# A change to a kernel

A Trainium2 kernel in raw Bass. Each change is traced through the code before it is run; then its result is given, and at the end why.

## The inputs

From the reference program:

~~~python
D_MODEL = 2048
BATCH = 1
SEQ = 512
DEPTH = 1
DEC_BATCH = 8
DEC_SEQ = 8
PAST_LEN = 4096
PAGE_SIZE = 128
MIX_WIDTH = D_MODEL
GLA_WIDTH = MIX_WIDTH // 2
SSD_WIDTH = MIX_WIDTH - GLA_WIDTH
GLA_HEADS = 4
GLA_HEAD_V = GLA_WIDTH // GLA_HEADS
GLA_HEAD_K = GLA_HEAD_V // 2
GLA_KDIM = GLA_HEADS * GLA_HEAD_K
GLA_LOWRANK = 16
GLA_GATE_NORMALIZER = 16.0
SSD_HEADDIM = 64
SSD_HEADS = SSD_WIDTH // SSD_HEADDIM
SSD_STATE = 128
SSD_GROUPS = 2
SSD_HPG = SSD_HEADS // SSD_GROUPS
SSD_CONV = 4
SSD_CONV_CH = SSD_WIDTH + 2 * SSD_GROUPS * SSD_STATE
FFN_DIM = 5632
FFN_CONV = 3
CHUNK = 64
EPS = 1e-6
IN_SIZES = (GLA_KDIM, GLA_KDIM, GLA_WIDTH, GLA_WIDTH, GLA_LOWRANK,
            SSD_WIDTH, SSD_CONV_CH, SSD_HEADS)
IN_COLS = sum(IN_SIZES)
kernel_name = "hymba_gla_ssd_convffn_step"
~~~

The reference program's inputs, by name, type and shape:

~~~text
x_prompt: float32 [1, 512, 2048]
x_sample: float32 [8, 8, 2048]
state_gla: float32 [1, 8, 4, 128, 256]
state_ssd: float32 [1, 8, 16, 64, 128]
state_ssd_conv: float32 [1, 8, 3, 1536]
state_ffn_conv: float32 [1, 8, 2, 11264]
norm_mix_pre: float32 [1, 2048]
norm_mix_post: float32 [1, 2048]
norm_ffn_pre: float32 [1, 2048]
norm_ffn_post: float32 [1, 2048]
w_in: float32 [1, 2048, 5664]
gla_w_gate2: float32 [1, 16, 512]
gla_b_gate: float32 [1, 512]
gla_norm: float32 [1, 256]
ssd_conv_w: float32 [1, 4, 1536]
ssd_conv_b: float32 [1, 1536]
ssd_dt_bias: float32 [1, 16]
ssd_A_log: float32 [1, 16]
ssd_D: float32 [1, 16]
ssd_norm: float32 [1, 1024]
w_out: float32 [1, 2048, 2048]
ffn_w_in: float32 [1, 2048, 11264]
ffn_conv_w: float32 [1, 3, 11264]
ffn_conv_b: float32 [1, 11264]
ffn_w_out: float32 [1, 5632, 2048]
~~~

## The kernel

This version passes the check below. Parts that the changes do not touch are left out, as marked.

~~~python
from contextlib import ExitStack
import numpy as np
import concourse.bass as bass
from concourse import mybir
F32 = mybir.dt.float32
F32R = mybir.dt.float32r
U8 = mybir.dt.uint8
ALU = mybir.AluOpType
ACT = mybir.ActivationFunctionType
P = 128
D = 2048
SEQ, BATCHES, DEC = 512, 8, 8
SMP = BATCHES * DEC
T = SEQ + SMP
KT = D // P
GH, GK, GV = 4, 128, 256
RANK = 16
SH, SD, SN, SG = 16, 64, 128, 2
SC = 4
F = 5632
FT = F // P
# ... lines 22 to 26 left out
HALF = T // 2
LEVELS = [CH >> (i + 1) for i in range(7)]
PAIR_TILES, PAIR_UNITS = 2, 4
IN_PAIRS = 22
OUT_PAIRS = KT // 2
OUT_UNIT0 = 2 + IN_PAIRS * PAIR_UNITS
OUT_TILE0 = 1 + IN_PAIRS * PAIR_TILES
FFN_UNIT0 = OUT_UNIT0 + OUT_PAIRS * PAIR_UNITS
BLOCKS = FT // 2
RING = 4
KP = KT // 2
UP_UNITS = KP // 2
STD = 4
# ... lines 40 to 51 left out
STD_FREES = (1, 5, 10, 12)
# ... lines 53 to 55 left out
BESIDE = 32
Z_N, Q_N, K_N, G_N, V_N, G2_N = 0, 8, 12, 16, 18, 26
GAP_TR, GAP_STEP, GAP_SMP, GAP_YNORM = 0, 5, 21, 31
# ... lines 59 to 70 left out
VE_ADDS = (3, 7, 10, 11, 14, 15)
# ... lines 72 to 78 left out
def build(nc, xT, weights, vecs, ident_d, masks_d, gate2, sconv_in, fconv_in, fvec_d, gla_in,
# ... lines 80 to 84 left out
    with ExitStack() as ctx:
        def sb(name, shape, dt=F32):
            return ctx.enter_context(nc.sbuf_tensor(name, shape, dt))
        def sem(name):
            return ctx.enter_context(nc.semaphore(name))
        raw = sb("raw", [P, 2, 8, P])
        sb("w_apart", [P, 16])
        w_hi = sb("w_hi", [P, RING, 8, P], F32R)
        w_lo = sb("w_lo", [P, RING, 8, P], F32R)
# ... lines 94 to 102 left out
        ident = sb("ident", [P, P])
        ones = sb("ones", [P, P])
# ... lines 105 to 108 left out
        rstd = sb("rstd", [P, T])
# ... lines 110 to 124 left out
        with nc.sbuf_tensor("tail", [P, 4736], F32) as tail:
# ... lines 126 to 130 left out
        psum_proj = ctx.enter_context(nc.psum_tensor("psum_proj", [P, 4, 512], F32))
        work = ctx.enter_context(nc.psum_tensor("psum_work", [P, 4, 512], F32))
        def V(name, j=0, rows=P):
            return vec[0:rows, COL[name] + j:COL[name] + j + 1]
        def A(off, n, rows=P):
            return arena[0:rows, off:off + n]
        def TL(off, n, rows=P):
# ... lines 138 to 149 left out
        S = TL(3712, 1024).rearrange("p (h v) -> p h v", h=GH)
# ... lines 151 to 189 left out
        def mix(d):
            return x_flat[:, 8 + d if d < 8 else 16 + d]
# ... lines 192 to 195 left out
        sq = [TL(2304, 576), TL(2880, 576)]
        sqsum = TL(3456, 576)
        rows_13, rows_14, rows_15 = smalls[:, 320:896], smalls[:, 1472:2048], TL(4032, 576)
        def xres(kt):
            return A(9216 + 576 * kt, 576) if kt < 13 else (rows_13, rows_14, rows_15)[kt - 13]
# ... lines 201 to 203 left out
        def h_of(kt):
            at = 0 if kt % 2 else 576
            return h_pair(kt // 2)[:, at:at + 576]
        def x_std(kt, low):
            if kt < 2:
                return w_third[:, T * (2 * kt + low):T * (2 * kt + low + 1)]
            slot = 2 * kt - 4 if kt < 6 else 2 * kt + 4 if kt < 12 else 2 * kt - 16
            return ops_a[:, T * (slot + low):T * (slot + low + 1)]
# ... lines 212 to 239 left out
        def g_at(slot, n=1):
            ops, at = (ops_a, 1152 * slot) if slot < 16 else (ops_b, 9216 + 1152 * (slot - 16))
            return ops[:, at:at + 1152 * n].rearrange("p (n h t) -> p n h t", h=2, t=T)
        def g_landing(slot, n=1):
# ... lines 244 to 254 left out
        hi_ready, lo_ready = sem("hi_ready"), sem("lo_ready")
        units_done = sem("units_done")
        taken = sem("taken")
# ... lines 258 to 260 left out
        h_m, y_m, added_p, added_v, ysq_sum = (sem(n) for n in ("h_m", "y_m", "added_p", "added_v", "ysq_sum"))
# ... lines 262 to 264 left out
        small_mm, small_out, sq_free, hsq_mm, ysq_mm = (sem(n) for n in (
            "small_mm", "small_out", "sq_free", "hsq_mm", "ysq_mm"))
        f_st, fo_st, tile_mm = (sem(n) for n in ("f_st", "fo_st", "tile_mm"))
# ... lines 268 to 270 left out
        rstd_ready = sem("rstd_ready")
# ... lines 272 to 293 left out
        hs_out = [sem("hs_out0"), sem("hs_out1")]
        sm_ready, hs_mm, hs_ready = sem("sm_ready"), sem("hs_mm"), sem("hs_ready")
        z_in, zsilu, yz, ysq_r, ysum, yroot, ymix, yhi = (sem(n) for n in (
            "z_in", "zsilu", "yz", "ysq_r", "ysum", "yroot", "ymix", "yhi"))
        sconv_st = sem("sconv_st")
        block_in = [sem("block_in%d" % i) for i in range(4)]
        squared, msum_mm, mroot = (sem(n) for n in ("squared", "msum_mm", "mroot"))
        h_st, ffn_in, st_hi = (sem(n) for n in ("h_st", "ffn_in", "st_hi"))
        f_tap0, f_padout, f_taps, f_silu, f_prod = (sem(n) for n in (
            "f_tap0", "f_padout", "f_taps", "f_silu", "f_prod"))
        x_sum, op_high, op_low = (sem(n) for n in ("x_sum", "op_high", "op_low"))
        ws_ready, whs_ready, wl_ready = (sem(n) for n in ("ws_ready", "whs_ready", "wl_ready"))
        p1_out, g_st = sem("p1_out"), sem("g_st")
        h_back, y_st = sem("h_back"), sem("y_st")
        block = ctx.enter_context(nc.Block())
        def gla_hi(kt, n=1):
            return gla_ops[:, 12 + kt:12 + kt + n] if kt < 4 else gla_ops[:, kt - 4:kt - 4 + n]
        def gla_lo(kt, n=1):
            return gla_ops[:, 4 + kt:4 + kt + n]
        def s0_landed(b):
            return (hs_in[b % 2], 16 * (2 * BATCHES // 2 + 1)) if b in (4, 5) else (s0_in[b % 2], 16 * (b // 2 - b // 6 + 1))
        def halves(ap):
            return ap.rearrange("p (n t) -> p n t", n=2)
        def proj(ring):
            return psum_proj[:, 2 * ring:2 * ring + 2, 0:HALF]
        def pair_of_banks(ring):
            return psum_proj[:, 2 * ring:2 * ring + 2, :] if ring < 2 else work[:, 2 * ring - 4:2 * ring - 2, :]
        def bank(n):
            return psum_proj[:, n % 8, 0:HALF] if n % 8 < 4 else work[:, n % 8 - 4, 0:HALF]
        def down_ring(m):
            return pair_of_banks(m % 4)
        def down_end(m):
            c, d = m // KT, m % KT
# ... lines 327 to 344 stand in the diff
        def cut(ap, n):
# ... lines 346 to 351 stand in the diff
            sp.dma_start(xin[0], xT[0]).then_inc(x_in[0], 16)
            sp.dma_start(raw[:, 0], weights[0]).then_inc(raw_in[0], 16)
            sp.dma_start(xin[1], xT[1]).then_inc(x_in[1], 16)
# ... lines 355 to 357 left out
            def weights_in(start, stop):
                with sp.Fori(start, stop) as i:
                    for j in range(2):
                        sp.wait_ge(lo_ready, 2 * i + j - 1)
# ... lines 362 to 367 left out
            for i in range(4):
                a, z = 2 * i, 2 * i + 2
                sp.wait_ge(*((x_read, i + 1) if i < 3 else (units_done, OUT_UNIT0 - 2)))
# ... lines 371 to 375 left out
            for unit in range(W_UNIT0 + 2, DOWN_UNIT0 + 2):
                sp.wait_ge(lo_ready, unit - 1)
                sp.wait_ge(wl_ready, unit - 1 - W_UNIT0)
                sp.dma_start(raw[:, unit % 2], weights[unit]).then_inc(raw_in[unit % 2], 16)
            weights_in((DOWN_UNIT0 + 2) // 2, UNITS // 2)
        @block.gpsimd
        def _(pool):
            def weight_lo(unit, slot, r):
                pool.wait_ge(hi_ready, unit + 1)
                nc.gpsimd.tensor_tensor(w_lo[:, slot], raw[:, r], w_hi[:, slot].bitcast(F32),
                                        ALU.subtract).then_inc(lo_ready, 1)
            weight_lo(0, 0, 0)
            weight_lo(1, 1, 1)
            def weights_lo(start, stop):
                with pool.Fori(start, stop) as i:
                    for j in range(4):
                        weight_lo(4 * i + 2 + j, (2 + j) % 4, j % 2)
            at_ynorm, at_h = (GAP_YNORM // 2 + N_TILE0 + 2) // 2, (FFN_UNIT0 + 4 - 2) // 4
            weights_lo(0, at_ynorm)
            for j in range(2):
                weight_lo(4 * at_ynorm + 2 + j, 2 + j, j)
            for j in range(4):
                pool.wait_ge(yhi, j + 1)
                nc.gpsimd.tensor_tensor(XC[:, j], XC[:, j], yh[:, j], ALU.subtract).then_inc(ylo, 1)
# ... lines 400 to 419 stand in the diff
                                            ALU.add).then_inc(ysq_sum, 1)
            pool.wait_ge(h_back, 16)
            for n in range(2):
                for kt in range(KT):
                    if kt not in VE_ADDS:
                        pool.wait_ge(y_m, KT * n + kt + 1)
                        a = cut(acc[:, kt], n)
                        nc.gpsimd.tensor_tensor(a, a, cut(x_hi[:, kt ^ 1].bitcast(F32), n), ALU.add).then_inc(added_p, 1)
        @block.scalar
        def _(act):
            def weight_hi(unit, half_unit, slot, r, wait=True):
                act.wait_ge(raw_in[r], 16 * half_unit + 16)
                if wait:
                    act.wait_ge(units_done, unit - 3)
                nc.scalar.activation(w_hi[:, slot], raw[:, r], ACT.Copy).then_inc(hi_ready, 1)
# ... lines 435 to 439 left out
            def root(out, psum, scale, done):
                nc.scalar.activation(halves(out), psum, ACT.Sqrt, bias=V("eps"), scale=scale).then_inc(done, 1)
            act.dma_start(vec[:], vecs).then_inc(vec_in, 16)
            act.dma_start(ident[:], ident_d).then_inc(const_in, 16)
# ... lines 444 to 466 left out
            for n in range(XBC_TILES):
# ... lines 468 to 477 left out
                nc.scalar.activation(conv_t[n % 2][:, 0:CONVW], q[:, 0:CONVW], ACT.Identity,
                                     bias=V("conv_b", n), scale=V("conv_w", 4 * n)).then_inc(tap0, 1)
# ... lines 480 to 494 left out
            def exp_of_rows(out, n):
                rows = work[:, 0:2, :].rearrange("p a (i u t) -> p (a i) u t", u=2, t=n)
# ... lines 497 to 703 left out
            def late(d):
# ... lines 705 to 726 left out
                if d == L + 6:
                    for h in range(GH):
                        act.wait_ge(gy, h + 1)
                        nc.scalar.activation(gla_hi(2 * h, 2), oT[:, 2 * h:2 * h + 2, :], ACT.Copy).then_inc(ghi, 1)
            for d in range(KT):
                weight_hi(OUT_UNIT0 + 4 + d, OUT_UNIT0 // 2 + 2 + d // 2, (2 + d) % 4, d % 2)
                late(d)
            act.wait_ge(mix_in, 4)
            for c in range(3):
                act.dma_start(A(9216 + 2304 * c, 2304), xT[c]).then_inc(block_in[c], 16)
            for j, to in enumerate((A(9216 + 3 * 2304, T), rows_13, rows_14, rows_15)):
                if j == 3:
                    act.wait_ge(gla_p_out, 16)
                    act.wait_ge(sconv_st, 16)
# ... lines 741 to 747 stand in the diff
                        act.wait_ge(sq_free, 4 * i + j + 8 * c + 1)
                        nc.scalar.activation(sq[j % 2], mix_of(c, i, j).rearrange("p o t -> p (o t)"),
                                             ACT.Square).then_inc(squared, 1)
                        if j == 1:
                            two_hi(4 * i + OUT_UNIT0 + 6 + d0, 2 * i + OUT_UNIT0 // 2 + 3 + d0 // 2, 0)
            def hi_std(n):
                unit = FFN_UNIT0 + n
                weight_hi(unit, unit // 2, (2 + n) % 4, n % 2)
            def hi_a(w):
# ... lines 757 to 793 stand in the diff
                nc.scalar.activation(x_ops(j, 0)[:, 0:a], h_pair(j)[:, 0:a], ACT.Copy)
                nc.scalar.activation(x_ops(j, 0)[:, a:], x_sums(j)[:, a:], ACT.Copy).then_inc(op_high, 1)
            def p1_copy(g):
                act.wait_ge(tile_mm, up_mm(g) + 1)
                if g > STD:
                    act.wait_ge(taken, up_taken(g) - 1)
                nc.scalar.activation(part0, bank(7 * (g - STD)), ACT.Copy).then_inc(p1_out, 1)
# ... lines 801 to 803 left out
            def states_in(c):
# ... lines 805 to 807 left out
                nc.scalar.activation(smp[:, :, :, 0:FC - 1],
                                     fstate[:, 32 * c:32 * c + 32].rearrange("p (j b t) -> p j b t", j=2, b=BATCHES),
                                     ACT.Copy).then_inc(f_st, 1)
            def tap_zero(c, j):
                act.wait_ge(taken, up_taken(c) + 5 + j if c >= STD else STD_TAKEN0 + 2 * c + 1 + j)
# ... lines 813 to 816 left out
                nc.scalar.activation(ftap[j][:, 0:FCONVW], fpad[j][:, 0:FCONVW], ACT.Identity,
                                     bias=fvec[:, t + 3:t + 4], scale=fvec[:, t:t + 1]).then_inc(f_tap0, 1)
            def new_states(c):
                o = fout[:, 36 * c:36 * c + 36].rearrange("p (j n) -> p j n", j=2)
                nc.scalar.activation(o[:, :, 0:FC - 1], fpads[:, :, SEQ:SEQ + FC - 1], ACT.Copy)
                nc.scalar.activation(samples(o[:, :, FC - 1:]), smp[:, :, :, DEC:], ACT.Copy).then_inc(f_padout, 1)
# ... lines 823 to 841 left out
            def hi_down(v):
                unit = DOWN_UNIT0 + v
# ... lines 844 to 938 left out
            last = FT - 1
# ... lines 940 to 973 left out
            def root_of_tokens(n):
# ... lines 975 to 977 left out
                nc.scalar.activation(rstd[0:w, 8 * n + 2:8 * n + 3], work[0:w, n, 450:451], ACT.Sqrt,
                                     bias=V("eps", rows=w), scale=1.0 / D).then_inc(mroot, 1)
            for n in range(2):
                for kt in range(KT):
# ... lines 982 to 984 left out
                    nc.scalar.activation(cut(fsq[kt % 2], n), cut(acc[:, kt], n), ACT.Square).then_inc(squared, 1)
                    if n and kt == 3:
                        act.wait_ge(fo_st, 16)
                        root_of_tokens(0)
            root_of_tokens(1)
# ... lines 990 to 996 stand in the diff
                for i in range(4):
                    rows_out(n, i)
# ... lines 999 to 1007 left out
        def _(pe):
# ... lines 1009 to 1018 left out
            def project(tile, unit, slot, ring, split=HALF, before=None, middle=None, behind=2, between=None):
                pe.wait_ge(taken, tile - behind + 3)
                for half in range(2):
                    pe.wait_ge(lo_ready, unit + half + 1)
# ... lines 1023 to 1036 left out
            def sum_tokens(sources, bank, done, start=True, stop=True):
                for n in range(2):
                    for i, s in enumerate(sources):
                        mm = nc.tensor.matmul(work[:, bank + n, 0:HALF], ones[:], s[:, n * HALF:(n + 1) * HALF],
                                              start=start and i == 0, stop=stop and i == len(sources) - 1)
                mm.then_inc(done, 1)
            def kt_of(tile, kt):
                slot = 2 * tile + kt // 8
# ... lines 1045 to 1326 left out
            for i in range(4):
                half, tile = i // 2, N_TILE0 + BESIDE - 2 + i % 2
                unit = 2 * (N_TILE0 + BESIDE - 2) + i
# ... lines 1330 to 1337 left out
                mm.then_inc(units_done, 1)
                gap(2 * BESIDE - 5 + i)
            def half_tile(tile, unit, slot, ring, ops, first=False, between=None):
                pe.wait_ge(taken, tile + 1)
                pe.wait_ge(lo_ready, unit + 1)
                for k in range(8):
# ... lines 1344 to 1346 left out
                    if k == 7:
                        mm.then_inc(units_done, 1)
                    if between:
                        between(k)
            def late(d):
                if d < L:
                    gla_batch(d + LATE_B)
                if L + 2 <= d < L + 2 + GH:
# ... lines 1355 to 1359 left out
                    sum_tokens([gsum2], 0, gsum)
            for d in range(KT):
                half_tile(OUT_TILE0 + d, OUT_UNIT0 + d, (2 + d) % 4, (1 + d) % 2,
                          lambda k: (x_hi[:, k], x_lo[:, k]), first=d == 0,
# ... lines 1364 to 1395 stand in the diff
                rings = (3, 2) if g % 2 else (1, 0)
                if g >= 2:
                    pe.wait_ge(taken, STD_TAKEN0 + 2 * (g - 1))
# ... lines 1399 to 1411 stand in the diff
                            if j and i % 8 == 7:
# ... lines 1413 to 1419 stand in the diff
                nc.tensor.matmul(to, w_h, lo, start=False, stop=False)
                return nc.tensor.matmul(to, w_l, hi, start=False, stop=last)
            def up_unit(g, u):
                w = UP_UNITS * (g - STD) + u
                hi, lo = w_slot(w, 0), w_slot(w, 1)
                pe.wait_ge(lo_ready, W_UNIT0 + w + 1)
                pe.wait_ge(wl_ready, w + 1)
                for kk in range(2):
                    kp = 2 * (LAST_UNITS[u] if g == FT - 1 else u) + kk
                    first, last = u == 0 and kk == 0, u == UP_UNITS - 1 and kk == 1
                    if g == STD:
                        pe.wait_ge(op_low, X_OPS0 + kp + 1)
                    for q, (wp, xo) in enumerate(PRODUCTS):
                        if first:
# ... lines 1434 to 1437 left out
                            if q == 1 and g > STD:
                                pe.wait_ge(p1_out, g - STD)
# ... lines 1440 to 1443 left out
                        if last and q < 6:
                            mm.then_inc(tile_mm, 1)
                mm.then_inc(units_done, 1)
# ... lines 1447 to 1449 left out
            def down_tile(m):
# ... lines 1451 to 1459 left out
                for n in range(2):
                    for k in range(K):
                        b, q = d * K + k, CHUNK_K0[c] + k
                        v = CHUNK_V0[c] + b // 8
                        if n == 0:
                            if b % 8 == 0:
                                pe.wait_ge(lo_ready, DOWN_UNIT0 + v + 1)
                            if d == 0:
                                pe.wait_ge(op_low, G_OPS0 + q + 1)
                        mm = three(down_ring(m)[:, n, 0:HALF], w_hi[:, (2 + v) % 4, b % 8], w_lo[:, (2 + v) % 4, b % 8],
                                   cut(g_part(q, 0), n), cut(g_part(q, 1), n), k == 0, k == K - 1)
                        if n == 1 and b % 8 == 7:
                            mm.then_inc(units_done, 1)
                if (K * (d + 1)) % 8:
                    mm.then_inc(tile_mm, 1)
            for m in range(4 * KT):
                down_tile(m)
            def last_down():
                for k in range(2):
                    pe.wait_ge(op_low, G_OPS0 + FT - 1 + k)
                for e in range(2 * KT):
                    n, d = e // KT, e % KT
                    v = CHUNK_V0[4] + d // 4
                    if n == 0 and d % 4 == 0:
                        pe.wait_ge(lo_ready, DOWN_UNIT0 + v + 1)
# ... lines 1485 to 1488 left out
                    for k in range(2):
                        mm = three(last_bank(e), w_hi[:, (2 + v) % 4, d % 4 * 2 + k], w_lo[:, (2 + v) % 4, d % 4 * 2 + k],
                                   cut(g_part(FT - 2 + k, 0), n), cut(g_part(FT - 2 + k, 1), n), k == 0, k == 1)
                    mm.then_inc(tile_mm, 1)
                    if e == KT + 3:
                        tokens_squared(0)
                    if e == KT + 6:
# ... lines 1496 to 1509 stand in the diff
                mm.then_inc(ysq_mm, 1)
            last_down()
# ... lines 1512 to 1514 left out
        def _(ve):
# ... lines 1516 to 1521 left out
            tt_op, ts_op, stt = nc.vector.tensor_tensor, nc.vector.tensor_scalar, nc.vector.scalar_tensor_tensor
            nc.vector.memset(ones[:], 1.0).then_inc(setup, 2)
# ... lines 1524 to 1617 left out
            def small(c, n, cols, mask):
# ... lines 1619 to 1621 left out
                last = work[0:n, 2, 256:256 + SH]
# ... lines 1623 to 1899 left out
            def late(d):
# ... lines 1901 to 1922 left out
                if d == L + 6:
                    for h in range(GH):
                        ve.wait_ge(ghi, h + 1)
                        tt_op(gla_lo(2 * h, 2), oT[:, 2 * h:2 * h + 2], gla_hi(2 * h, 2).bitcast(F32), ALU.subtract)\
                            .then_inc(mix_in, 1)
            for d in range(KT):
                ve.wait_ge(units_done, OUT_UNIT0 + d + 1)
                nc.vector.tensor_copy(halves(mix(d)), proj((1 + d) % 2)).then_inc(taken, 1)
                late(d)
            ve.wait_ge(gla_p_out, 16)
            nc.vector.memset(sqsum, 0.0).then_inc(sq_free, 2)
            ve.wait_ge(taken, OUT_TILE0 + KT + 2)
            def add_square(c, i, j):
                ve.wait_ge(squared, 4 * i + j + 8 * c + 1)
# ... lines 1937 to 1943 stand in the diff
                        tt_op(o, proj((1 + j) % 2), o, ALU.add).then_inc(taken, 1)
                        if j:
                            add_square(c, i, j - 1)
                    add_square(c, i, 3)
            def weight_sums(w):
                ve.wait_ge(raw_in[w % 2], 16 * ((W_UNIT0 + w) // 2) + 16)
# ... lines 1950 to 1956 stand in the diff
                settle()
                own(tt_op(s[:, 2], s[:, 1], r[:, 1], ALU.add))
                settle()
                tt_op(s[:, 3], s[:, 2], r[:, 2], ALU.add).then_inc(ws_ready, 1)
            def weight_lows(w):
                ve.wait_ge(hi_ready, W_UNIT0 + w + 1)
                if w == 0:
                    ve.wait_ge(lo_ready, W_UNIT0)
                tt_op(w_slot(w, 1)[:, 0:6], raw[:, w % 2, 2:8], w_slot(w, 0)[:, 0:6].bitcast(F32), ALU.subtract)\
                    .then_inc(lo_ready, 1)
                ve.wait_ge(whs_ready, w + 1)
                ve.wait_ge(ws_ready, w + 1)
                tt_op(w_slot(w, 1)[:, 6:14], w_sum, w_slot(w, 0)[:, 6:14].bitcast(F32), ALU.subtract).then_inc(wl_ready, 1)
            def reciprocals(count, n_range=(0, 1)):
                ve.wait_ge(mroot, count)
                w = TOK_TILES[2][1]
                for n in n_range:
                    nc.vector.reciprocal(rstd[:, 8 * n:8 * n + 2], rstd[:, 8 * n:8 * n + 2])
# ... lines 1975 to 1995 stand in the diff
                h = h_pair(j)
                stt(h[:, 0:T], h[:, 0:T], V("ffn_pre", 2 * j + 1), rstd[:], ALU.mult, ALU.mult)
# ... lines 1998 to 2004 stand in the diff
                    ve.wait_ge(op_low, X_OPS0 + j)
                h, f = h_pair(j), x_sums(j)
                b21, b22, b11, b12 = (h[:, n * HALF:(n + 1) * HALF] for n in range(4))
                def s(n):
                    return f[:, n * HALF:(n + 1) * HALF]
                settle()
                own(tt_op(s(T1), b12, b11, ALU.subtract))
                settle()
                own(tt_op(s(T2), s(T1), b22, ALU.subtract))
                tt_op(s(T3), b12, b22, ALU.subtract)
                settle()
                tt_op(s(T4), b21, s(T2), ALU.add).then_inc(x_sum, 1)
            def x_lows(j):
                ve.wait_ge(op_high, X_OPS0 + j + 1)
# ... lines 2019 to 2021 left out
                tt_op(x_ops(j, 1)[:, a:], x_sums(j)[:, a:], x_ops(j, 0)[:, a:].bitcast(F32), ALU.subtract)\
                    .then_inc(op_low, 1)
# ... lines 2024 to 2028 left out
            def take_std(g, j):
                pd, banks = fpad[j], pair_of_banks(((1, 0), (3, 2))[g % 2][j])
                ve.wait_ge(units_done, FFN_UNIT0 + UP_UNITS * (g + 1))
# ... lines 2032 to 2168 left out
            def take_last(e):
                ve.wait_ge(tile_mm, LAST_MM0 + e + 1)
                a = cut(acc[:, e % KT], e // KT)
                tt_op(a, last_bank(e), a, ALU.add).then_inc(taken, 1)
            def y_of(n, kt):
# ... lines 2174 to 2180 stand in the diff
                    ve.wait_ge(y_m, KT * n + kt + 1)
                    tt_op(a, a, cut(x_hi[:, kt ^ 1].bitcast(F32), n), ALU.add).then_inc(added_v, 1)
# ... lines 2183 to 2195 stand in the diff
    return np.swapaxes(rows.reshape((-1, P) + rows.shape[1:]), 0, 1)
def _weights(w_in, w_out, f_in, f_out):
    cut = np.cumsum([0, GH * GK, GH * GK, GH * GV, GH * GV, RANK, SH * SD, SH * SD + 2 * SG * SN, SH])
    q, k, v, g, lr, z, xbc, dt = (np.arange(cut[i], cut[i + 1]) for i in range(8))
# ... lines 2200 to 2202 left out
    std = f_in.reshape(2, 8, P, 2, FT, P)[:, :, :, :, :STD].transpose(4, 0, 3, 2, 1, 5).reshape(-1, P, 8, P)
# ... lines 2204 to 2285 left out
~~~

## The check

Each version is built for the chip and then run in the instruction-level simulator with its race detector on. The run must end, and the outputs must be finite and agree with the reference within bounds. A version can fail by a data race, a semaphore race, a deadlock, NaN or inf, wrong values, a read of memory that it has not written, or a refusal by the build. The simulator fills memory that was never written with NaN and refuses most reads of bytes that still belong to an earlier tile.

## Change 1, to the kernel above

~~~diff
--- before.py
+++ after.py
@@ -327,18 +327,25 @@
             last = CHUNKS[c] * (d + 1) - 1
             return (units_done, DOWN_UNIT0 + CHUNK_V0[c] + last // 8 + 1) if last % 8 == 7 else (
                 tile_mm, DOWN_MM0 + sum((CHUNKS[i // KT] * (i % KT + 1)) % 8 != 0 for i in range(m + 1)))
-        STD_TAKEN0 = OUT_TILE0 + 2 * KT + 2
+        HALF_TILES = 4
+        HALF_TILE0, HALF_UNIT0 = KT - HALF_TILES, OUT_UNIT0 + 2 * KT - HALF_TILES
+        HALF_TAKEN0 = OUT_TILE0 + KT + HALF_TILE0 + 2
+        HALF_SQUARES0 = HALF_TILE0
+        H_SQUARES0 = HALF_SQUARES0 + 2 * HALF_TILES
+        Y_SQUARES0 = H_SQUARES0 + 2 * KT
+        STD_TAKEN0 = HALF_TAKEN0 + 2 * HALF_TILES
         UP_TAKEN0 = STD_TAKEN0 + 2 * STD
         DOWN_TAKEN0 = UP_TAKEN0 + 6 * (FT - STD)
         LAST_TAKEN0 = DOWN_TAKEN0 + 4 * KT
-        UP_MM0 = len(STD_FREES)
+        FREE_MM0 = HALF_TILES
+        UP_MM0 = FREE_MM0 + len(STD_FREES)
         DOWN_MM0 = UP_MM0 + 6 * (FT - STD)
         LAST_MM0 = DOWN_MM0 + sum((CHUNKS[m // KT] * (m % KT + 1)) % 8 != 0 for m in range(4 * KT))
         def up_taken(g):
             return UP_TAKEN0 + 6 * (g - STD)
         def up_mm(g):
             return UP_MM0 + 6 * (g - STD)
-        X_OPS0, G_OPS0 = KT, KT + KP
+        X_OPS0, G_OPS0 = 2 * KT, 2 * KT + KP
         G_BATCHES = ((0, 4), (4, 3), (7, 4), (11, 3), (14, 2), (16, 3), (19, 3), (22, 4), (26, 3), (29, 3),
                      (32, 3), (35, 2), (37, 3), (40, 2), (42, 1), (43, 1))
         L = BATCHES - LATE_B
@@ -346,6 +353,8 @@
             return ap[:, n * HALF:(n + 1) * HALF]
         def last_bank(e):
             return pair_of_banks((0, 1, 3)[e // 2 % 3])[:, e % 2, 0:HALF]
+        def half_bank(e):
+            return psum_proj[:, (2, 3, 0, 1)[e % 4], 0:HALF]
         TOK_TILES = ((0, P), (P, P), (2 * P, HALF - 2 * P))
         @block.sync
         def _(sp):
@@ -400,20 +409,33 @@
             for j in range(2):
                 weight_lo(4 * at_ynorm + 4 + j, j, j)
             weights_lo(at_ynorm + 1, at_h - 1)
-            for j in range(4):
-                if j == 3:
-                    pool.wait_ge(sq_free, KT + 2)
-                weight_lo(4 * at_h - 2 + j, (2 + j) % 4, j % 2)
+            def std_lo(j):
+                weight_lo(FFN_UNIT0 + j, (2 + j) % 4, j % 2)
+            def add_x(n, kt):
+                pool.wait_ge(h_m, KT * n + kt + 1)
+                pool.wait_ge(block_in[kt // 4], 64 if kt >= 12 else 16)
+                h = cut(h_of(kt), n)
+                nc.gpsimd.tensor_tensor(h, h, cut(xres(kt), n), ALU.add).then_inc(added_p, 1)
+            std_lo(0)
+            add_x(0, 0)
+            add_x(0, 1)
+            std_lo(1)
+            for kt in range(2, 8):
+                add_x(0, kt)
+            std_lo(2)
+            for kt in range(8, 11):
+                add_x(0, kt)
+            std_lo(3)
+            for kt in range(11, KT):
+                add_x(0, kt)
             for kt in range(KT):
-                pool.wait_ge(h_m, kt + 1)
-                pool.wait_ge(block_in[kt // 4], 64 if kt >= 12 else 16)
-                nc.gpsimd.tensor_tensor(h_of(kt), h_of(kt), xres(kt), ALU.add).then_inc(added_p, 1)
+                add_x(1, kt)
             weights_lo(at_h, (W_UNIT0 - 2) // 4)
             pool.wait_ge(wl_ready, WUNITS)
             weights_lo((DOWN_UNIT0 - 2) // 4, (UNITS - 2) // 4)
             for n in range(2):
                 for kt in range(1, KT - 1):
-                    pool.wait_ge(squared, 2 * KT + KT * n + kt + 1)
+                    pool.wait_ge(squared, Y_SQUARES0 + KT * n + kt + 1)
                     if n or kt > 1:
                         pool.wait_ge(ysq_sum, (KT - 2) * n + kt - 1)
                     nc.gpsimd.tensor_tensor(cut(fsum, n), cut(fsq[0] if kt == 1 else fsum, n), cut(fsq[kt % 2], n),
@@ -741,7 +763,7 @@
                 act.dma_start(to, xT[3, :, T * j:T * (j + 1)]).then_inc(block_in[3], 16)
             for c in range(2):
                 d0 = 8 * c + KT
-                with act.Fori(0, 2) as i:
+                with act.Fori(0, 2 - c) as i:
                     two_hi(4 * i + OUT_UNIT0 + 4 + d0, 2 * i + OUT_UNIT0 // 2 + 2 + d0 // 2, 2)
                     for j in range(4):
                         act.wait_ge(taken, 4 * i + j + OUT_TILE0 + d0 + 3)
@@ -757,37 +779,63 @@
                 unit = W_UNIT0 + w
                 act.wait_ge(raw_in[w % 2], 16 * (unit // 2) + 16)
                 if w == 0:
-                    act.wait_ge(tile_mm, 1)
+                    act.wait_ge(tile_mm, FREE_MM0 + 1)
                 else:
                     act.wait_ge(units_done, unit - 2 if w >= 3 else W_UNIT0 - 2 if w == 1 else W_UNIT0)
                 nc.scalar.activation(w_slot(w, 0)[:, 0:6], raw[:, w % 2, 2:8], ACT.Copy).then_inc(hi_ready, 1)
             def hi_s(w):
                 act.wait_ge(ws_ready, w + 1)
                 nc.scalar.activation(w_slot(w, 0)[:, 6:14], w_sum, ACT.Copy).then_inc(whs_ready, 1)
-            act.wait_ge(msum_mm, 1)
-            for n in range(2):
+            def mix_square(e):
+                n, j = divmod(e, HALF_TILES)
+                act.wait_ge(taken, HALF_TAKEN0 + e + 1)
+                act.wait_ge(sq_free, HALF_SQUARES0 + e + 1)
+                nc.scalar.activation(cut(sq[e % 2], n), cut(mix(HALF_TILE0 + j), n), ACT.Square).then_inc(squared, 1)
+            def mix_root(n):
+                act.wait_ge(msum_mm, 2 * n + 1)
                 w = TOK_TILES[2][1]
                 nc.scalar.activation(rstd[:, 8 * n:8 * n + 2], work[:, 2 + n, 448:450], ACT.Sqrt, bias=V("eps"),
                                      scale=1.0 / D)
-                last = nc.scalar.activation(rstd[0:w, 8 * n + 2:8 * n + 3], work[0:w, 2 + n, 450:451], ACT.Sqrt,
-                                            bias=V("eps", rows=w), scale=1.0 / D)
-            last.then_inc(mroot, 1)
-            for kt in range(KT):
-                act.wait_ge(added_p, kt + 1)
-                nc.scalar.activation(x_std(kt, 0), h_of(kt), ACT.Copy, scale=V("ffn_pre", kt)).then_inc(op_high, 1)
+                nc.scalar.activation(rstd[0:w, 8 * n + 2:8 * n + 3], work[0:w, 2 + n, 450:451], ACT.Sqrt,
+                                     bias=V("eps", rows=w), scale=1.0 / D).then_inc(mroot, 1)
+            def h_high(n, kt):
+                act.wait_ge(added_p, KT * n + kt + 1)
+                h = cut(h_of(kt), n)
+                nc.scalar.activation(cut(x_std(kt, 0), n), h, ACT.Copy, scale=V("ffn_pre", kt)).then_inc(op_high, 1)
                 if kt >= 2:
-                    act.wait_ge(hsq_mm, kt - 1)
-                nc.scalar.activation(sq[kt % 2], h_of(kt), ACT.Square).then_inc(squared, 1)
-                if kt % 2:
+                    act.wait_ge(hsq_mm, KT * n + kt - 1)
+                nc.scalar.activation(cut(sq[kt % 2], n), h, ACT.Square).then_inc(squared, 1)
+                if n and kt % 2:
                     act.dma_start(h_spill[kt - 1:kt + 1].rearrange("n p t -> p n t"),
                                   h_pair(kt // 2).rearrange("p (n t) -> p n t", n=2)).then_inc(h_st, 16)
-                if kt == 11:
-                    hi_std(4)
+            for e in range(HALF_TILES):
+                mix_square(e)
+            mix_root(0)
+            hi_std(0)
+            mix_square(4)
+            hi_std(1)
+            h_high(0, 0)
+            mix_square(5)
+            h_high(0, 1)
+            hi_std(2)
+            mix_square(6)
+            h_high(0, 2)
+            h_high(0, 3)
+            hi_std(3)
+            mix_square(7)
+            h_high(0, 4)
+            h_high(0, 5)
+            mix_root(1)
+            for kt in range(6, KT):
+                h_high(0, kt)
+            for kt in range(KT):
+                h_high(1, kt)
+            hi_std(4)
+            hi_std(5)
             act.dma_start(fvec, fvec_d.rearrange("p b c -> p (b c)")).then_inc(ffn_in, 16)
             act.dma_start(fstate[:, 0:672], fconv_in.rearrange("p b c -> p (b c)")[:, 0:672]).then_inc(ffn_in, 16)
-            act.wait_ge(hsq_mm, KT)
+            act.wait_ge(hsq_mm, 2 * KT)
             root(rstd[:], work[:, 0:2, 0:HALF], 1.0 / D, mroot)
-            hi_std(5)
             def x_highs(j):
                 act.wait_ge(x_sum, j + 1)
                 a = DIRECT * HALF
@@ -990,7 +1038,7 @@
             def rows_out(n, i):
                 by_ve = sum(kt < 4 * (i + 1) for kt in VE_ADDS)
                 act.wait_ge(added_v, len(VE_ADDS) * n + by_ve)
-                act.wait_ge(added_p, KT + (KT - len(VE_ADDS)) * n + 4 * (i + 1) - by_ve)
+                act.wait_ge(added_p, 2 * KT + (KT - len(VE_ADDS)) * n + 4 * (i + 1) - by_ve)
                 act.dma_start(yT[i, :, :, n * HALF:(n + 1) * HALF], acc[:, 4 * i:4 * i + 4, n * HALF:(n + 1) * HALF])\
                     .then_inc(y_st, 16)
             for n in range(2):
@@ -1364,32 +1412,63 @@
                           between=lambda k: before_gap(2 * BESIDE - 1 + d, k))
                 late(d)
             pe.wait_ge(mix_in, GH)
-            with pe.Fori(0, KT // 4) as i:
+            with pe.Fori(0, HALF_TILE0 // 4) as i:
                 for j in range(4):
                     half_tile(4 * i + j + OUT_TILE0 + KT, 4 * i + j + OUT_UNIT0 + KT, (2 + j) % 4, (1 + j) % 2,
                               lambda k: (gla_hi(k)[:, 0], gla_lo(k)[:, 0]))
-            def keep_clock(count):
-                for _ in range(count):
-                    nc.tensor.matmul(work[:, 0, 0:P], ones[:], ident[:], start=True, stop=True)
-            keep_clock(12)
-            pe.wait_ge(sq_free, KT + 2)
-            for n in range(2):
+            def part_product(to, slot, k, a, b, first, last, hi, lo):
+                nc.tensor.matmul(to, w_hi[:, slot, k], hi[:, a:b], start=first, stop=False)
+                nc.tensor.matmul(to, w_hi[:, slot, k], lo[:, a:b], start=False, stop=False)
+                return nc.tensor.matmul(to, w_lo[:, slot, k], hi[:, a:b], start=False, stop=last)
+            def mix_sums(n):
+                pe.wait_ge(sq_free, HALF_SQUARES0 + HALF_TILES * (n + 1) + 2)
                 for i, (t, w) in enumerate(TOK_TILES):
                     mm = nc.tensor.matmul(work[0:w, 2 + n, 448 + i:449 + i], cut(sqsum, n)[:, t:t + w], ones[:, 0:1],
                                           start=True, stop=True)
-            mm.then_inc(msum_mm, 1)
-            keep_clock(6)
-            pe.wait_ge(rstd_ready, 2)
-            for n in range(2):
+                mm.then_inc(msum_mm, 1)
+            def mix_rows(n):
+                pe.wait_ge(rstd_ready, 2 + n)
                 for i, (t, w) in enumerate(TOK_TILES):
                     mm = nc.tensor.matmul(work[:, 2 + n, t:t + w], rstd[0:w, 8 * n + i:8 * n + i + 1].broadcast_to([w, P]),
                                           ident[0:w, 0:w], start=True, stop=True)
-            mm.then_inc(msum_mm, 1)
-            keep_clock(16)
-            def h_arrives(kt):
-                pe.wait_ge(squared, KT + kt + 1)
-                sum_tokens([sq[kt % 2]], 0, hsq_mm, kt == 0, kt == KT - 1)
-                pe.wait_ge(op_low, kt + 1)
+                mm.then_inc(msum_mm, 1)
+            for e in range(2 * HALF_TILES):
+                n, j = divmod(e, HALF_TILES)
+                unit = HALF_UNIT0 + j
+                if n == 0:
+                    pe.wait_ge(lo_ready, unit + 1)
+                pe.wait_ge(taken, HALF_TAKEN0 + (e - 3 if n else j // 2 - 1))
+                for k in range(8):
+                    mm = part_product(half_bank(e), (2 + j) % 4, k, n * HALF, (n + 1) * HALF, k == 0, k == 7,
+                                      gla_hi(k)[:, 0], gla_lo(k)[:, 0])
+                    if e == 4 and k == 4:
+                        mix_sums(0)
+                    if e == 5 and k == 1:
+                        mix_rows(0)
+                mm.then_inc(units_done if n else tile_mm, 1)
+            def h_arrives(n, kt):
+                pe.wait_ge(squared, H_SQUARES0 + KT * n + kt + 1)
+                nc.tensor.matmul(work[:, n, 0:HALF], ones[:], cut(sq[kt % 2], n), start=kt == 0, stop=kt == KT - 1)\
+                    .then_inc(hsq_mm, 1)
+                pe.wait_ge(op_low, KT * n + kt + 1)
+            def first_std():
+                for n, a, b in ((0, 0, 256), (1, 256, T)):
+                    for kt in range(KT):
+                        h_arrives(n, kt)
+                        for j in range(2):
+                            unit = 2 * (kt // 8) + j
+                            if kt == 0:
+                                pe.wait_ge(taken, HALF_TAKEN0 + (8 if n else 5 + 2 * j))
+                            if n == 0 and kt % 8 == 0:
+                                pe.wait_ge(lo_ready, FFN_UNIT0 + unit + 1)
+                            mm = part_product(pair_of_banks(1 - j)[:, n, 0:b - a], (2 + unit) % 4, kt % 8, a, b,
+                                              kt == 0, kt == KT - 1, x_std(kt, 0), x_std(kt, 1))
+                        if n and kt % 8 == 7:
+                            mm.then_inc(units_done, 2)
+                        if n == 0 and kt == 1:
+                            mix_sums(1)
+                        if n == 0 and kt == 3:
+                            mix_rows(1)
             def up_std(g):
                 order = LAST_STD if g == STD - 1 else range(KT)
                 steps = [(0, 1, 2, 3)] + [(i,) for i in range(4, KT)] if g == 1 else [(i,) for i in range(KT)]
@@ -1399,13 +1478,11 @@
                 for step in steps:
                     for j in range(2):
                         if g == 1 and j and 0 in step:
-                            pe.wait_ge(mroot, 2)
+                            pe.wait_ge(mroot, 3)
                         for i in step:
                             kt = order[i]
                             half, k = kt // 8, kt % 8
                             n = 4 * g + 2 * half + j
-                            if g == 0 and j == 0:
-                                h_arrives(kt)
                             if i % 8 == 0:
                                 pe.wait_ge(lo_ready, FFN_UNIT0 + n + 1)
                             mm = products((2 + n) % 4, k, rings[j], 256, i == 0, i == KT - 1, x_std(kt, 0), x_std(kt, 1))
@@ -1413,7 +1490,8 @@
                                 mm.then_inc(units_done, 2)
                             if j and g == STD - 1 and i in STD_FREES:
                                 mm.then_inc(tile_mm, 1)
-            for g in range(STD):
+            first_std()
+            for g in range(1, STD):
                 up_std(g)
             def three(to, w_h, w_l, hi, lo, first, last):
                 nc.tensor.matmul(to, w_h, hi, start=first, stop=False)
@@ -1496,14 +1574,14 @@
                         roots_to_rows(0)
             def tokens_squared(n):
                 pe.wait_ge(ysq_sum, (KT - 2) * (n + 1))
-                pe.wait_ge(squared, 2 * KT + KT * (n + 1))
+                pe.wait_ge(squared, Y_SQUARES0 + KT * (n + 1))
                 for i, (t, w) in enumerate(TOK_TILES):
                     for s, part in enumerate((fsum, fsq[(KT - 1) % 2])):
                         mm = nc.tensor.matmul(work[0:w, n, 448 + i:449 + i], cut(part, n)[:, t:t + w], ones[:, 0:1],
                                               start=s == 0, stop=s == 1)
                 mm.then_inc(ysq_mm, 1)
             def roots_to_rows(n):
-                pe.wait_ge(rstd_ready, 3 + n)
+                pe.wait_ge(rstd_ready, 4 + n)
                 for i, (t, w) in enumerate(TOK_TILES):
                     mm = nc.tensor.matmul(work[:, n, t:t + w], rstd[0:w, 8 * n + i:8 * n + i + 1].broadcast_to([w, P]),
                                           ident[0:w, 0:w], start=True, stop=True)
@@ -1937,7 +2015,7 @@
                 ve.wait_ge(sq_free, 4 * i + j + 8 * c + 2)
                 tt_op(sqsum, sqsum, sq[j % 2], ALU.add).then_inc(sq_free, 1)
             for c in range(2):
-                with ve.Fori(0, 2) as i:
+                with ve.Fori(0, 2 - c) as i:
                     for j in range(4):
                         ve.wait_ge(units_done, 4 * i + j + OUT_UNIT0 + KT + 8 * c + 1)
                         o = mix_of(c, i, j).rearrange("p o (n t) -> p (o n) t", n=2)
@@ -1950,7 +2028,7 @@
                 if w:
                     ve.wait_ge(wl_ready, w)
                 else:
-                    ve.wait_ge(tile_mm, 1)
+                    ve.wait_ge(tile_mm, FREE_MM0 + 1)
                 r = raw[:, w % 2].rearrange("p (a k) n -> p a (k n)", k=2)
                 s = w_sum.rearrange("p (a k) n -> p a (k n)", k=2)
                 own(tt_op(s[:, 0:2], r[:, 1:4:2], r[:, 0:1].broadcast_to([P, 2, 2 * P]), ALU.add))
@@ -1975,21 +2053,73 @@
                     r = rstd[0:w, 8 * n + 2:8 * n + 3]
                     last = nc.vector.reciprocal(r, r)
                 last.then_inc(rstd_ready, 1)
-            reciprocals(1)
-            ve.wait_ge(msum_mm, 2)
-            def x_low_std(kt):
-                ve.wait_ge(op_high, kt + 1)
-                stt(x_std(kt, 1), h_of(kt), V("ffn_pre", kt), x_std(kt, 0).bitcast(F32), ALU.mult, ALU.subtract)\
-                    .then_inc(op_low, 1)
+            def take_half(e):
+                n, j = divmod(e, HALF_TILES)
+                if n:
+                    ve.wait_ge(units_done, HALF_UNIT0 + j + 1)
+                else:
+                    ve.wait_ge(tile_mm, e + 1)
+                o = cut(mix(HALF_TILE0 + j), n)
+                tt_op(o, half_bank(e), o, ALU.add).then_inc(taken, 1)
+            def add_half(e):
+                n = e // HALF_TILES
+                ve.wait_ge(squared, HALF_SQUARES0 + e + 1)
+                ve.wait_ge(sq_free, HALF_SQUARES0 + e + 2)
+                tt_op(cut(sqsum, n), cut(sqsum, n), cut(sq[e % 2], n), ALU.add).then_inc(sq_free, 1)
+            def h_main(n, kt):
+                if kt == 0:
+                    ve.wait_ge(msum_mm, 2 * n + 2)
+                stt(cut(h_of(kt), n), cut(mix((kt + 8) % KT), n), V("mix_post", kt), work[:, 2 + n, 0:HALF],
+                    ALU.mult, ALU.mult).then_inc(h_m, 1)
+            def h_low(n, kt):
+                ve.wait_ge(op_high, KT * n + kt + 1)
+                stt(cut(x_std(kt, 1), n), cut(h_of(kt), n), V("ffn_pre", kt), cut(x_std(kt, 0), n).bitcast(F32),
+                    ALU.mult, ALU.subtract).then_inc(op_low, 1)
+            take_half(0)
+            for e in range(1, HALF_TILES):
+                take_half(e)
+                add_half(e - 1)
+            add_half(3)
+            reciprocals(1, (0,))
+            take_half(4)
+            h_main(0, 0)
+            h_main(0, 1)
+            add_half(4)
+            h_main(0, 2)
+            h_main(0, 3)
+            take_half(5)
+            h_low(0, 0)
+            add_half(5)
+            h_main(0, 4)
+            h_low(0, 1)
+            h_main(0, 5)
+            take_half(6)
+            h_main(0, 6)
+            add_half(6)
+            h_low(0, 2)
+            h_main(0, 7)
+            h_low(0, 3)
+            take_half(7)
+            h_main(0, 8)
+            add_half(7)
+            h_low(0, 4)
+            h_main(0, 9)
+            h_low(0, 5)
+            h_main(0, 10)
+            reciprocals(2, (1,))
+            h_low(0, 6)
+            for kt in range(11, KT):
+                h_main(0, kt)
+                h_low(0, kt - 4)
+            for kt in range(4):
+                h_main(1, kt)
+                h_low(0, kt + 12)
             for kt in range(KT):
-                stt(halves(h_of(kt)), halves(mix((kt + 8) % KT)), V("mix_post", kt), work[:, 2:4, 0:HALF],
-                    ALU.mult, ALU.mult).then_inc(h_m, 1)
-                if kt >= 2:
-                    x_low_std(kt - 2)
-            x_low_std(KT - 2)
-            x_low_std(KT - 1)
+                if kt + 4 < KT:
+                    h_main(1, kt + 4)
+                h_low(1, kt)
             nc.vector.memset(fpads[:, :, 0:FC - 1], 0.0)
-            ve.wait_ge(mroot, 2)
+            ve.wait_ge(mroot, 3)
             own(nc.vector.reciprocal(rstd[:], rstd[:]))
             settle()
             def normalise(j):
@@ -1998,7 +2128,7 @@
                 own(stt(h[:, T:2 * T], h[:, T:2 * T], V("ffn_pre", 2 * j), rstd[:], ALU.mult, ALU.mult))
             def form(j):
                 if 2 <= j < 5:
-                    ve.wait_ge(tile_mm, j)
+                    ve.wait_ge(tile_mm, FREE_MM0 + j)
                 if j == 5:
                     ve.wait_ge(units_done, W_UNIT0)
                 if j in (1, 6, 7):
@@ -2174,7 +2304,7 @@
                 if kt == 0:
                     ve.wait_ge(ysq_mm, 2 * n + 2)
                     ve.wait_ge(h_back, 16)
-                    ve.wait_ge(squared, 2 * KT + KT * (n + 1))
+                    ve.wait_ge(squared, Y_SQUARES0 + KT * (n + 1))
                 a = cut(acc[:, kt], n)
                 stt(a, a, V("ffn_post", kt), work[:, n, 0:HALF], ALU.mult, ALU.mult).then_inc(y_m, 1)
                 if kt in VE_ADDS:
@@ -2183,13 +2313,13 @@
             for e in range(2 * KT):
                 take_last(e)
                 if e == KT + 4:
-                    reciprocals(3, (0,))
+                    reciprocals(4, (0,))
                 if KT + 8 <= e:
                     y_of(0, e - KT - 8)
             for kt in range(KT - 8, KT):
                 y_of(0, kt)
                 if kt == KT - 5:
-                    reciprocals(4, (1,))
+                    reciprocals(5, (1,))
             for kt in range(KT):
                 y_of(1, kt)
 def _tiles(rows):
~~~

### Trace

1. Hunks in order.
 - Constants: `HALF_TILES`, `HALF_TAKEN0`, `HALF_SQUARES0`, `H_SQUARES0`, `Y_SQUARES0`, `FREE_MM0`, `X_OPS0`.
 - `half_bank`: banks 0-3 of `psum_proj`.
 - Pool: `std_lo` and `add_x` interleaved; `h_of`, `xres`, `added_p`.
 - Scalar: loop cut to `2 - c` trips; `mix_square`, `mix_root`, `h_high`, `hi_std` interleaved; `sq`, `squared`, `op_high`, `mroot`.
 - `rows_out`: `added_p` base.
 - Tensor: last four mix tiles by token halves, `mix_sums`, `mix_rows`, `first_std`; `tile_mm`, `units_done`, `msum_mm`, `hsq_mm`.
 - Output sums: new bases of `squared` and `rstd_ready`.
 - Vector: `take_half`, `add_half`, `h_main`, `h_low`; `sqsum`, `taken`, `sq_free`, `h_m`, `op_low`.

2. Numbers. `OUT_UNIT0`=90, `OUT_TILE0`=45, `FFN_UNIT0`=122. So `HALF_UNIT0`=118, `HALF_TAKEN0`=45+16+12+2=75, `HALF_SQUARES0`=12, `H_SQUARES0`=20, `Y_SQUARES0`=52. `STD_TAKEN0` becomes 83 against 79: eight half takes replace four whole ones, so the difference of 4 is right. The loops leave 8+4=12 squares and `taken` at 75.

3. Does the shortened scalar loop lose weights? For c=1, i=0 the `two_hi` calls cover units 118-121; the dropped trip covered 122-125. `hi_std(0..3)` takes those over, slot `(2 + n) % 4`. `hi_std(0)` waits `units_done` 119, which is unit 118 done (e=4), the previous user of slot 2. Closed.

4. PSUM reuse in the half tiles. e=0,1 use banks 2,3 and wait `taken` 74, tile 10's take; e=2,3 use banks 0,1 and wait 75, tile 11's take. e=4 waits 76 (e=0 taken), e=7 waits 79. In `first_std`, bank 2 waits 80 (e=4), bank 0 waits 82 (e=6), and banks 3 and 1 wait 83. Each is the take that frees the bank, or for bank 3 a later one. Closed by `HALF_TAKEN0 + (8 if n else 5 + 2 * j)`.

5. Reuse of `sq`, scalar side. Square index s needs add s-2; `sq_free` starts at 2, so after add s-2 it is s+1. `mix_square(e)` waits 12+e+1: exact. `h_high(0, 0)` rewrites half 0 of `sq[0]`, last read by `add_half(2)`; `mix_square(4)`, earlier on the same engine, waits 17, which is that add. `h_high(0, 1)` is covered by `mix_square(5)` waiting 18. `h_high(1, 0)` follows `mix_root(1)`, which waits `msum_mm` 3, and `mix_sums(1)` waits `sq_free` 22, all adds. The write side closes.

6. Does the reader of `sq` wait for the right square? `add_half(e)` has `ve.wait_ge(squared, HALF_SQUARES0 + e + 1)`. Both `mix_square` and `h_high` do `.then_inc(squared, 1)`, and the scalar program interleaves them. Counting completions on that FIFO engine:
 - `mix_square(0..3)`: 13, 14, 15, 16.
 - `mix_square(4)`: 17.
 - `h_high(0, 0)`: 18.
 - `mix_square(5)`: 19.
 - `h_high(0, 1)`: 20.
 - `mix_square(6)`: 21.
 - `h_high(0, 2)`, `h_high(0, 3)`: 22, 23.
 - `mix_square(7)`: 24.
 `add_half(0..4)` wait 13-17, which match. `add_half(5)` waits 18, which the square of `h_high(0, 0)` supplies; the value it reads, half 1 of `sq[1]`, is written by the 19th. `add_half(6)` waits 19 where 21 is needed, `add_half(7)` waits 20 where 24 is needed.

7. Could something else order `add_half(5)` after `mix_square(5)`? Vector order is `take_half(5)`, `h_low(0, 0)`, `add_half(5)`. `h_low(0, 0)` waits `op_high` 1, incremented by the Copy in `h_high(0, 0)`, earlier than `mix_square(5)`. The remaining wait is `sq_free` 19, Vector's own `add_half(4)`. `mix_square(5)` itself only waits `taken` 81, from `take_half(5)`, and `sq_free` 18. Nothing joins its write to the read. The engines are independent processors ordered only by semaphores, as the Trainium skill's architecture overview puts it. So VectorE reads `cut(sq[1], 1)` while ScalarE may still be writing it: an unordered read and write of the same SBUF bytes.

8. `add_half(6)`: `h_low(0, 2)` comes after it, and the preceding `h_low(0, 1)` needs only `op_high` 2, before `mix_square(6)`. Unordered again. For `add_half(7)`, the preceding `h_low(0, 3)` needs `op_high` 4, still before `mix_square(7)`. Three reads are exposed. Stale data there would be earlier finite squares, so NaN does not follow.

9. Does the same miscount stall the tensor engine? `h_arrives(0, 0)` waits 21, reached at `mix_square(6)`, which needs no `hsq_mm`. `h_arrives(0, 1)` waits 22, given by `h_high(0, 2)`, which needs `hsq_mm` 1. `h_arrives(0, 2)` waits 23, from `h_high(0, 3)`, needing `hsq_mm` 2. `h_arrives(0, 3)` waits 24, from `mix_square(7)`, needing `taken` 83; `take_half(7)` follows `h_low(0, 3)`, which needs only the Copy. Each wait is late rather than early, and no cycle forms. From there on the count is aligned, 20 plus kt plus one.

10. Other cycles. `mix_sums(0)` inside e=4 waits `sq_free` 18, after `add_half(3)`, placed before `take_half(4)` on Vector. `mix_rows(0)` in e=5 waits `rstd_ready` 2 from `reciprocals(1, (0,))`, also ahead of `take_half(4)`. Pool's `std_lo(1)` needs `hi_std(1)`, which needs e=5. `std_lo(3)` after `add_x(0, 10)` needs `h_main(0, 10)`, whose predecessors through `h_low(0, 5)` need only units 0 and 1. No deadlock.

11. Counters renumbered: `mroot` 1, 2, then 3 for the whole root, 4 and 5 at the end; `added_p` base 32; `op_low` base 32; `tile_mm` has four extra increments, matched by `FREE_MM0`. Closed. The placement of `w_third`, `gla_ops` and `h_pair` is in left-out lines; nothing is claimed about early writes over them.

12. Weighing: the tokens are counted by one semaphore shared between two interleaved streams. All its increments come from one engine in order, so a wait is always met by the same increment; it is simply the wrong one. That makes a data race on `sq`, not a semaphore race. It holds on every schedule, since no happens-before edge exists, and it precedes any comparison of values. The forecast is a data race at `add_half(5)` on the half-1 bytes of `sq[1]`.

Verdict before the run: it fails with a data race (chance of passing: 4 in 100).

### Result

The version failed with a data race.

~~~text
RaceCondition: Single-core race (core 0)
READ(tail) without proper synchronization with prior op WRITE(tail) which is Activation instruction #467, but this READ is only synchronized with Activation instructions through #466.
Prior Instruction I-2066 : ACT Activation wait:S[sq_free]>=18 out=[dt.float32@tail_set+3168:[[4736, 128], [1, 288]]] in=[dt.float32@x_flat_set+16992:[[18432, 128], [1, 288]], 0, 1, 0] func=ActivationFunctionType.Square  update:S[squared]++1
Current Instruction I-25022 : DVE TensorTensor wait:S[sq_free]>=19 out=[dt.float32@tail_set+3744:[[4736, 128], [1, 288]]] in=[dt.float32@tail_set+3744:[[4736, 128], [1, 288]], dt.float32@tail_set+3168:[[4736, 128], [1, 288]]] op=AluOpType.add  update:S[sq_free]++1
~~~

## Trying a fix

Steps 6 and 7 found this: `sq_free` 18 is `mix_square(5)` writing `tail` 3168, half 1 of `sq[1]`; `sq_free` 19 is `add_half(5)` reading it, synchronised only through #466. The repair gives `add_half` the true positions, also mending e=6 and 7.

~~~diff
--- before.py
+++ after.py
@@ -2064,5 +2064,5 @@
             def add_half(e):
                 n = e // HALF_TILES
-                ve.wait_ge(squared, HALF_SQUARES0 + e + 1)
+                ve.wait_ge(squared, HALF_SQUARES0 + (1, 2, 3, 4, 5, 7, 9, 12)[e])
                 ve.wait_ge(sq_free, HALF_SQUARES0 + e + 2)
                 tt_op(cut(sqsum, n), cut(sqsum, n), cut(sq[e % 2], n), ALU.add).then_inc(sq_free, 1)
~~~

The waits become 13 to 17, 19, 21 and 24, each reached by the matching square. The new risk is a cycle: 24 needs `h_high(0, 3)`, hence `hsq_mm` 2, but `h_arrives(0, 1)` supplies that before `mix_sums(1)` waits for `sq_free` 22, and `take_half(7)` precedes `add_half(7)`. The late waits in `h_arrives` stay safe. Early writes over buffers placed in left-out lines could still hide a second race. Chance of passing: 85 in 100.

The patched version passed the check.

The run confirms that the waits 19, 21 and 24 order `add_half(5)` to `add_half(7)` after their squares, and that no cycle follows; nothing was run on a chip. The patch cures the fault and keeps the interleaving. Its price is a tuple that must be recounted whenever the scalar order changes. The late `h_arrives` waits remain, safe by steps 9 and 10. The forecast's doubt about left-out buffers was a guess, and no race showed there.

## Why change 1 failed

The deciding rule is in the message: a read must be synchronized with the write it depends on, not with an earlier instruction of the same engine. Before the change every mix square preceded every `h_of` square, so position in `squared` named the square.

The hazard is not only the simulator's. The Trainium skill's architecture overview says engines synchronize only through semaphores and unsynced access to the same memory is a real hazard. Not run on a chip.

The trace in hindsight. The forecast of the trace was right. Steps 6 and 7 decided it.

Step 10 is inexact in its words. It says the predecessors "need only units 0 and 1", but `take_half(7)` is among them and waits `units_done` 122. `h_low(0, 4)` also follows `hi_std(3)` on ScalarE, which waits `units_done` 122. No cycle results, and the patched version ran to its end.

Steps 6 and 8 also named `add_half(6)` and `add_half(7)`, which the failing run never reported; the patched version mends all three together, so no run tested those two alone. Step 11 left the `w_third` and `gla_ops` overlays open; the passing run raised no complaint about them.

To carry over. When a change interleaves two streams of increments of one semaphore on an engine, list the increments in the new program order and check for each wait which instruction brings the count to its threshold.
